# A change to a kernel

A Trainium2 kernel in raw Bass. Each change is traced through the code before it is run; then its result is given, and at the end why.

## The inputs

From the reference program:

~~~python
D_MODEL = 1024
BATCH = 1
SEQ = 512
DEPTH = 1
CHUNK = 64
MEM_LEN = 256
EPS = 1e-6
NEG = -1e30
FOX_HEAD_DIM = 64
D_FOX = 3 * D_MODEL // 4
FOX_HEADS = D_FOX // FOX_HEAD_DIM
Q_BLOCK = 128
D_S5 = 3 * D_MODEL // 4
S5_GROUP = 16
S5_GROUPS = D_S5 // S5_GROUP
S5_STATE = 64
D_MEM = D_MODEL // 2
MEM_HEADS = 4
MEM_HEAD_DIM = D_MEM // MEM_HEADS
N_BRANCH = 3
IN_SIZES = (D_FOX, D_FOX, D_FOX, FOX_HEADS, D_FOX,
            D_S5, D_S5,
            D_MEM, D_MEM,
            N_BRANCH * D_MODEL)
N_IN = sum(IN_SIZES)
DEPTH_2 = 2
HEAD_DIM = 64
A_Q_HEADS = 8
A_KV_HEADS = 2
B_GROUPS = ((128, 1), (512, 4), (2048, 16))
B_HEADS = 4
N_B = len(B_GROUPS)
D_FF = 4 * D_MODEL
GRID_W = 64
ROPE_THETA = 10000.0
A_Q_W = A_Q_HEADS * HEAD_DIM
A_KV_W = A_KV_HEADS * HEAD_DIM
B_W = B_HEADS * HEAD_DIM
IN_SIZES_2 = [A_Q_W, A_KV_W, A_KV_W] + [B_W] * (3 * N_B) + [D_MODEL, D_MODEL]
IN_W = sum(IN_SIZES_2)
IN_SPLITS = [int(v) for v in np.cumsum(IN_SIZES_2)[:-1]]
def setup_inputs(seed=0):
    out = dict(first_inputs(seed))
    for name, value in second_inputs(seed + 1).items():
        if name != "x":
            out[name + "_2"] = value
    return out
def setup_inputs(seed=0):
    import zlib
    import numpy as np
    out = dict(_drawn_inputs(seed))
    spreads = {}
    factors = {'g_norm': 8.0,
     'g_mem_norm': 8.0,
     'g_final': 2.84,
     'b_merge': 8.0,
     'lam_re': 64.0,
     'lam_im': 64.0,
     'log_step': 64.0,
     's5_b_re': 64.0,
     's5_b_im': 64.0,
     's5_c_re': 64.0,
     's5_c_im': 64.0,
     'b_glu': 8.0,
     'g_mix_2': 5.105,
     'q_norm_a_2': 8.0,
     'k_norm_a_2': 8.0,
     'q_norm_b_2': 8.0,
     'k_norm_b_2': 8.0}
    for name, (base, spread) in spreads.items():
        noise = np.random.default_rng([zlib.crc32(name.encode()), seed]).standard_normal(out[name].shape)
        drawn = base * np.exp(spread * noise) if base else spread * noise
        out[name] = __import__('jax').numpy.asarray(drawn.astype(out[name].dtype))
    for name, factor in factors.items():
        out[name] = (out[name] * factor).astype(out[name].dtype)
    return out
~~~

## The kernel

This version passes the check below. Parts that the changes do not touch are left out, as marked.

~~~python
import itertools
import math
import numpy as np
import concourse.bass as bass
from concourse import mybir
F32 = mybir.dt.float32
F32R = mybir.dt.float32r
I32 = mybir.dt.int32
ALU = mybir.AluOpType
ACT = mybir.ActivationFunctionType
AX_X = mybir.AxisListType.X
P = 128
# ... lines 13 to 15 left out
KD = D // P
# ... lines 17 to 45 left out
        self.sem = sem
        self.total = 0
class Stage:
    def __init__(self, K, entry, tensor_entry):
        self.K = K
# ... lines 51 to 73 left out
class Kit:
    def __init__(self, nc):
# ... lines 76 to 78 left out
        self.done = {}
# ... lines 80 to 90 left out
    def sig(self, name):
        if name not in self.signals:
            self.signals[name] = Signal(self.nc.alloc_semaphore(name))
        return self.signals[name]
# ... lines 95 to 102 left out
        for engine, signal in last.items():
# ... lines 104 to 133 left out
            engine.wait_ge(self.sig("half_split").sem, self.position[(key[0], min(key[1], 1))] + 1)
    def weight_used(self, key, sem, value):
        if key[1] is None:
            self.done[key[0]] = (sem, value)
# ... lines 138 to 140 left out
def load_weights(K, sp):
    for i, (src, _, _, _) in enumerate(K.slabs):
        for turn in K.sync_turns.get(i, ()):
            turn(sp)
        if i >= SLOTS:
            j = i - SLOTS
            if K.slabs[j][3]:
                sp.wait_ge(K.sig("half_split").sem, K.position[(j, 1)] + 1)
            else:
                sp.wait_ge(*K.done[j])
# ... lines 151 to 163 left out
def split_weights(K, pool):
# ... lines 165 to 183 left out
    for j in range(2, len(K.half_at)):
# ... lines 185 to 196 left out
        if i == K.first["f"] and c == 1:
# ... lines 198 to 205 left out
def plan_slabs(K, T):
    halves = 0
    landed = [0] * SLOTS
    K.first = {}
    def add(name, w, rows, col0, cols, split=True, part=None, pairs=False, width=SLAB_W, below=None):
        nonlocal halves
        for c in range(0, cols, width):
# ... lines 213 to 228 left out
            K.first.setdefault(name, len(K.slabs))
# ... lines 230 to 236 left out
    K.ada_after = {}
    K.ada_order = []
    K.ada_slab = {}
    n_ada = [0, 0]
    def ada(l, half=1):
# ... lines 242 to 247 left out
        K.ada_after[key] = len(K.slabs)
        K.ada_slab[len(K.slabs)] = (l, i)
        K.ada_order.append((l, i))
        K.done[len(K.slabs)] = (K.sig("ada_scaled").sem, l * 24 + i + 1)
# ... lines 252 to 285 left out
    for l in range(LAYERS):
# ... lines 287 to 299 left out
        for what, kg in FF_ORDER:
            for c in range(4):
                if what == 1:
                    add(f"ff1{l}{kg}{c}", T["w_ff1_2"][l], dm, 0, FF, part=4 * kg + c)
# ... lines 304 to 309 left out
    K.half_at = {h: key for key, h in K.position.items()}
# ... lines 311 to 347 left out
def tiles_stage(K, tiles, banks, act=None, dve=None, act_on=None, after=None, entry=None, arriving=None, tensor_entry=None, act_lead=4,
                also=None, ahead=None, ada_bank=7, late=None, entry_at=None, waits=None, ada_lead=2, ada_lag=3, back=None, done=0):
    nc, ps = K.nc, K.ps
    made, taken, between = (K.sig(s) for s in ("tile_made", "tile_taken", "act_to_dve"))
    m0, t0, b0 = made.total, taken.total, between.total
    after = after or {}
# ... lines 354 to 371 left out
    bufs = (ada_bank if ada else 8) // banks
    both = act is not None and dve is not None
# ... lines 374 to 378 left out
    with K.stage(entry, arriving[2] if arriving else tensor_entry) as block:
        @block.tensor
        def _(pe):
# ... lines 382 to 392 left out
            first = 0
            if arriving is not None:
                first = 2 + done
                size = len(tiles[0])
                per = 1 if tiles[0][0][5][1] is None else 3
                for j in range(0, size, per):
                    pe.wait_ge(arriving[0].sem, arriving[1] + max(j // per + 1, arriving[3]))
                    for n in range(done, done + 2):
# ... lines 401 to 404 left out
            for n, t in enumerate(tiles):
                if n < first:
# ... lines 407 to 412 left out
                if n in after:
                    pe.wait_ge(taken.sem, t0 + after[n] + 1)
# ... lines 415 to 419 left out
                for s in ada.get(n - ada_lag, []):
                    ada_sum(K, pe, s, ada_bank)
                if back is not None and n - 1 >= back.first:
                    back.turn(pe, n - 1, t0)
            if late is None:
                for s in rest:
                    ada_sum(K, pe, s, ada_bank)
            if back is not None:
                back.turn(pe, N - 1, t0)
        if act is None and (ada or also is not None):
            @block.scalar
            def _(e):
                for n in range(N):
                    for s in ada.get(n, []):
                        ada_scale(K, e, s)
                    if also is not None:
                        also(e, n)
        if act is not None:
            @block.scalar
            def _(e):
                j = 0
                for n in range(N):
# ... lines 442 to 449 left out
                    if also is not None:
                        also(e, n)
                    if back is not None and n >= back.first:
                        back.copy(e, n)
        if dve is not None:
            @block.vector
            def _(e):
                for n in range(N):
                    if ahead is not None:
                        ahead(e, n)
                    early = ada.get(n, []) if n == 0 and arriving is not None else []
# ... lines 461 to 466 left out
                    for s in ada.get(n - ada_lag, []):
                        ada_take(K, e, s, ada_bank)
# ... lines 469 to 471 left out
                if late is None:
                    for s in rest:
                        ada_take(K, e, s, ada_bank)
# ... lines 475 to 478 left out
        K.close(scalar=between)
    n_ada = sum(len(x) for x in ada.values())
    K.sig("ada_taken").total += n_ada
    K.close(tensor=made, vector=taken)
    if n_ada:
        K.close(ada=K.sig("ada_taken"))
class TurnBack:
    def __init__(self, K, first, banks):
        self.K, self.first, self.banks = K, first, banks
        self.turned, self.copied = K.sig("out_turned"), K.sig("out_copied")
        K.xo = K.region("xo", [P, TT, D], 0)
    def turn(self, pe, n, t0):
        K, m = self.K, n - self.first
# ... lines 492 to 497 left out
    def copy(self, e, n):
        K, m = self.K, n - self.first
# ... lines 500 to 502 left out
class Stream:
    def __init__(self, K, tiles, banks, take, arriving=None, also=None):
        self.K, self.tiles, self.banks, self.take_one = K, tiles, banks, take
        self.arriving, self.also = arriving, also
# ... lines 507 to 518 left out
    def feed(self, pe, upto):
        K = self.K
        while self.fed < upto:
            n = self.whole(self.fed)
            j = self.fed - (self.ends[n - 1] if n else 0)
            if self.arriving is not None and n < 2:
                k, x = divmod(self.fed, 6)
                n, j = x // 3, 3 * k + x % 3
                if x == 0:
# ... lines 528 to 533 left out
                    pe.wait_ge(self.arriving[0].sem, self.arriving[1] + k + 1)
# ... lines 535 to 539 left out
            if key not in self.seen and (self.arriving is None or n >= 2):
# ... lines 541 to 547 left out
    def take(self, e, upto):
        while self.took < self.whole(upto):
# ... lines 550 to 553 left out
            if self.also is not None:
                self.also(e, n)
def products(bank, rows, cols, pairs, key):
    return [(bank, rows, cols, a, b, key, i == 0, i == len(pairs) - 1) for i, (a, b) in enumerate(pairs)]
def column_tiles(K, slab0, n_tiles, kt, rhs, n=SEQ, bank=0):
    out = []
    for m in range(n_tiles):
        s = slab0
        for _ in range(m // 2):
            s = K.next_slab(s)
        c = (m % 2) * P
        if K.slabs[s][3]:
            hi, lo = K.half(s, m % 2)
            rh, rl = rhs
            pairs = [p for k in range(kt) for p in ((hi[:, k, :], rh[:, k, 0:n]), (hi[:, k, :], rl[:, k, 0:n]),
                                                    (lo[:, k, :], rh[:, k, 0:n]))]
            out.append(products(bank, P, (0, n), pairs, (s, m % 2)))
        else:
            w = K.slot(s)
            out.append(products(bank, P, (0, n), [(w[:, k, c:c + P], rhs[:, k, 0:n]) for k in range(kt)], (s, None)))
    return out
# ... lines 575 to 596 left out
class Unnormed:
    def __init__(self, K, src, gain):
        self.K, self.src, self.gain = K, src, gain
# ... lines 600 to 603 left out
    def round_up(self, e, k):
        K = self.K
        K.nc.scalar.activation(K.hT[0][:, k, :], self.src[:, k, :], ACT.Copy, scale=self.gain[:, k:k + 1]
                               ).then_inc(self.high.sem, 1)
    def low_part(self, e, k):
        K = self.K
        e.wait_ge(self.high.sem, self.base + k + 1)
        K.nc.vector.scalar_tensor_tensor(K.hT[1][:, k, :], self.src[:, k, :], self.gain[:, k:k + 1],
                                         K.hT[0][:, k, :].bitcast(F32), ALU.mult, ALU.subtract).then_inc(self.low.sem, 1)
def norm_stage(K, src, gain, dst, shift, sums, last, unnormed, tiles, places, made, take, twice=None):
    nc, v, ps = K.nc, K.nc.vector, K.ps
    tile_banks, turn_bank, root_bank, shift_bank, other_bank, chunk_banks = places
    K.rms_count += 1
    c = K.rms_count
    outer_rstd = K.region(f"outer_rstd{c}", [P, SEQ], 53248)
    rstd = K.region(f"rstd{c}", [P, SEQ], 55296)
    if chunk_banks is None:
        in_sbuf = K.region(f"normed{c}", [P, 2, SEQ], 57344)
        tmp = [in_sbuf[:, k, :] for k in range(2)]
    else:
        tmp = [ps[:, k, :] for k in chunk_banks]
    nar = K.narrow
    turned, root, inverted, spread, copied, scaled, high, low, used = (K.sig(s) for s in (
        "sums_turned", "root_ready", "root_inverted", "rstd_spread", "rstd_copied", "norm_scaled", "norm_high",
        "norm_low", "unnormed_used"))
    t0, o0, i0, w0, c0, s0, h0, l0, u0 = (g.total for g in (turned, root, inverted, spread, copied, scaled, high, low, used))
    taken, outer = K.sig("tile_taken"), K.sig("outer_normed")
    made0 = made.total
    if twice is None:
        with K.stage({}) as block:
            @block.scalar
            def _(e):
                nc.scalar.activation(nar[:, 6, 0:1], K.eps[:, 0:1], ACT.Sqrt)
    with K.stage(tensor_entry={}) as block:
        @block.tensor
        def _(pe):
            def products_of(k):
                pe.wait_ge(unnormed.low.sem, unnormed.base + k + 1)
                for n, t in enumerate(tiles):
                    if k == 0:
                        K.weight_here(pe, t[0][5])
                    for x in range(3 * k, 3 * k + 3):
                        _, rows, cols, lhsT, rhs, _, start, stop = t[x]
                        ins = nc.tensor.matmul(ps[0:rows, tile_banks[n], cols[0]:cols[1]], lhsT, rhs, start=start, stop=stop)
                ins.then_inc(used.sem, 1)
            def shift_of(n, k):
                for x in (3 * k, 3 * k + 2):
                    ins = nc.tensor.matmul(ps[:, shift_bank, 2 * n:2 * n + 2], tiles[n][x][3], K.shift_two[:, k, :],
                                           start=x == 0, stop=x == 3 * KD - 1)
                if (n, k) == (len(tiles) - 1, KD - 1):
                    ins.then_inc(made.sem, len(tiles))
            def turn(bank, parts):
                for t in range(TT):
                    for n, x in enumerate(parts):
                        ins = nc.tensor.matmul(ps[:, bank, t:t + 1], x[:, t * P:(t + 1) * P], K.ones[:, 0:1],
                                               start=n == 0, stop=n == len(parts) - 1)
                ins.then_inc(turned.sem, 1)
            def spread_root(bank, row):
                for t in range(TT):
                    ins = nc.tensor.transpose(ps[:, bank, t * P:(t + 1) * P], nar[:, row, t:t + 1].broadcast_to([P, P]),
                                              K.ident)
                ins.then_inc(spread.sem, 1)
            pe.wait_ge(taken.sem, taken.total - 2)
            for k in range(KD):
                products_of(k)
                if twice is not None:
                    squared, summed = twice[0]
                    for h in (2 * k, 2 * k + 1):
                        shift_of(h // KD, h % KD)
                    if k == 1:
                        pe.wait_ge(taken.sem, taken.total)
                        pe.wait_ge(summed.sem, summed.total)
                        pe.wait_ge(squared.sem, squared.total - 1)
                        turn(turn_bank, (sums, last))
                    if k == 3:
                        pe.wait_ge(inverted.sem, i0 + 1)
                        spread_root(root_bank, 4)
                    if k == 4:
                        pe.wait_ge(squared.sem, squared.total)
                        turn(other_bank, (twice[3], twice[4]))
                    if k == 6:
# ... lines 685 to 695 stand in the diff
                pe.wait_ge(copied.sem, c0 + 1)
        @block.scalar
        def _(e):
            unnormed.round_up(e, KD - 1)
            e.wait_ge(turned.sem, t0 + 1)
            if twice is not None:
                nc.scalar.activation(nar[:, 3, :], ps[:, turn_bank, 0:TT], ACT.Sqrt, bias=K.eps_squared, scale=1.0 / D
                                     ).then_inc(root.sem, 1)
                e.wait_ge(turned.sem, t0 + 2)
                nc.scalar.activation(nar[:, 0, :], ps[:, other_bank, 0:TT], ACT.Sqrt, bias=K.eps[:, 0:1], scale=1.0 / D
                                     ).then_inc(root.sem, 1)
            else:
                nc.scalar.activation(nar[:, 3, :], ps[:, turn_bank, 0:TT], ACT.Sqrt, bias=K.eps[:, 0:1], scale=1.0 / D
                                     ).then_inc(root.sem, 1)
            def round_up(k):
                e.wait_ge(scaled.sem, s0 + k + 1)
                e.wait_ge(used.sem, u0 + k + 1)
                nc.scalar.activation(dst[0][:, k, :], tmp[k % 2], ACT.Identity, bias=shift[:, k:k + 1]
                                     ).then_inc(high.sem, 1)
            for k in range(KD):
                round_up(k)
                if k == 1 and twice is not None:
                    e.wait_ge(spread.sem, w0 + 2)
                    nc.scalar.activation(outer_rstd[:, :], ps[:, other_bank, :], ACT.Copy).then_inc(copied.sem, 1)
        @block.vector
        def _(e):
            unnormed.low_part(e, KD - 1)
            e.wait_ge(root.sem, o0 + 1)
            v.reciprocal(nar[:, 4, :], nar[:, 3, :]).then_inc(inverted.sem, 1)
            def low_part(k):
                e.wait_ge(high.sem, h0 + k + 1)
                v.scalar_tensor_tensor(dst[1][:, k, :], tmp[k % 2], shift[:, k:k + 1], dst[0][:, k, :].bitcast(F32),
                                       ALU.add, ALU.subtract).then_inc(low.sem, 1)
            e.wait_ge(spread.sem, w0 + 1)
            for k in range(KD):
                if k >= 2:
                    e.wait_ge(low.sem, l0 + k - 1)
                v.scalar_tensor_tensor(tmp[k % 2], src[:, k, :], gain[:, k:k + 1],
                                       ps[:, root_bank, :], ALU.mult, ALU.mult).then_inc(scaled.sem, 1)
                if k == 0 and twice is not None:
                    e.wait_ge(root.sem, o0 + 2)
                    v.reciprocal(nar[:, 1, :], nar[:, 0, :]).then_inc(inverted.sem, 1)
                if k >= 1:
                    low_part(k - 1)
            low_part(KD - 1)
            K.link(e, "dve_step", v.tensor_copy(rstd[:, :], ps[:, root_bank, :]))
            e.wait_ge(made.sem, made0 + len(tiles))
            for n in range(len(tiles)):
                K.link(e, "dve_step", v.tensor_reduce(K.shift_of[:, n:n + 1], ps[:, shift_bank, 2 * n:2 * n + 2], AX_X, ALU.add))
                take(e, n, ps[:, tile_banks[n], :], rstd[:, :])
            if twice is not None:
                e.wait_ge(copied.sem, c0 + 1)
                for k in range(KD):
                    ins = v.scalar_tensor_tensor(twice[2][:, k, :], src[:, k, :], twice[1][:, k:k + 1], outer_rstd[:, :],
                                                 ALU.mult, ALU.mult)
                ins.then_inc(outer.sem, 1)
    n = 0 if twice is None else 1
    turned.total += 1 + n
    root.total += 1 + n
    inverted.total += 1 + n
    spread.total += 1 + n
    copied.total += n
    scaled.total += KD
    high.total += KD
    low.total += KD
    used.total += KD
    K.close(tensor=spread)
    before = dict(K.last)
    K.close(scalar=high, vector=low)
    if twice is not None:
        outer.total += 1
        K.close(vector=outer)
    return low, l0, before, 1
def attention_stage(K, steps, probs, turned, first_slab, stream=None, paces=None, beside=None):
    nc, ps = K.nc, K.ps
    names = ("scores_made", "max_made", "exp_made", "sum_inverted", "probs_made", "probs_turned", "turned_copied",
             "values_made", "values_copied")
    S, M, X, I, Q, T, C, V, N = (K.sig(s) for s in names)
    s0, mm0, x0, i0, q0, t0, c0, v0, n0 = (g.total for g in (S, M, X, I, Q, T, C, V, N))
    U = len(steps)
# ... lines 776 to 822 left out
    with K.stage() as block:
# ... lines 824 to 886 left out
        def _(e):
            for i in range(U + LAG + 1):
                if stream is not None:
                    stream.take(e, paces[i])
                if i < U:
# ... lines 892 to 897 left out
                    for u in range(2):
                        nc.scalar.activation(probs[i % P_BUFS][:, u, 0:w], s_view(i, u, w), ACT.Exp,
                                             bias=K.negmax[:, i % 4, u:u + 1],
# ... lines 901 to 923 left out
        def _(e):
            for i in range(U + LAG + 2):
# ... lines 926 to 933 left out
                if i < U:
# ... lines 935 to 942 left out
                    if st["bias"] is not None:
                        for u in range(2):
                            x = nc.vector.tensor_tensor_reduce(
                                out=s_view(i, u, w), in0=s_view(i, u, w), in1=st["bias"](u), scale=1.0, scalar=-3e38,
# ... lines 947 to 973 left out
    K.close(tensor=V, scalar=C, vector=N)
def wide_attention_stage(K, steps, probs, turned, stream, paces):
    nc, ps = K.nc, K.ps
    names = ("scores_made", "max_made", "exp_made", "sum_inverted", "probs_made", "probs_turned", "turned_copied",
             "values_made", "values_copied")
    S, M, X, I, Q, T, C, V, N = (K.sig(s) for s in names)
# ... lines 980 to 984 left out
    with K.stage() as block:
# ... lines 986 to 1025 left out
        def _(e):
            for i in range(U + 1):
# ... lines 1028 to 1036 left out
                if i < U:
# ... lines 1038 to 1040 left out
                    for u in range(2):
                        nc.scalar.activation(probs[i % 3][:, u, 0:W], scores_of(u), ACT.Exp, bias=K.negmax[:, i % 4, u:u + 1],
# ... lines 1043 to 1046 left out
        def _(e):
            for i in range(U + 1):
# ... lines 1049 to 1056 left out
                if i < U:
                    st = steps[i]
                    e.wait_ge(S.sem, s0 + i + 1)
                    for u in range(2):
                        x = nc.vector.tensor_tensor_reduce(
                            out=scores_of(u), in0=scores_of(u), in1=st["bias"](u), scale=1.0, scalar=-3e38,
# ... lines 1063 to 1075 left out
    K.close(tensor=V, scalar=C, vector=N)
# ... lines 1077 to 1103 left out
def s5_stages(K, T, arriving):
# ... lines 1105 to 1159 left out
    K.fox = dict(qA=qA, kA=kA, vS=vS, forget=forget, causal=causal, memn=memn, here=here, load_forget=load_forget)
    bb1, bb2 = B1, B2
    ps = K.ps
# ... lines 1163 to 1176 left out
    K.sync_turns[K.first["u"] + SLOTS] = [load_parameters]
    tiles = []
    for name in ("u", "gs", "q", "k"):
        tiles += column_tiles(K, K.first[name], 6, KD, K.hT)
    tiles += [[m[:5] + ((K.first["f"], 2),) + m[6:] for m in t] for t in column_tiles(K, K.first["f"], 1, KD, K.hT)]
    for i in range(3):
        tiles += token_tiles(K, K.first["v"] + i, K.hT)
# ... lines 1184 to 1191 left out
    def take(e, n, ps):
# ... lines 1193 to 1199 left out
        if n == F_N:
            return nc.scalar.activation(flog, ps[0:FOX_H, :], ACT.Identity, bias=K.b_forget[:, 0:1])
# ... lines 1202 to 1212 left out
    def also(e, n):
# ... lines 1214 to 1229 left out
    stream = Stream(K, tiles, [6 + n % 2 for n in range(len(tiles))], take, arriving, also)
# ... lines 1231 to 1287 left out
    slab0 = K.first["u"]
    K.sync_turns[slab0 + 6] = [first_turn]
    slab_at = lambda x: slab0 + (x // 48 if x < 600 else 13 + (x - 600) // 96)
    for n in range(PARTS):
        K.sync_turns.setdefault(min(slab_at(out_at[n]) + 3, K.first["glu_z0"] + (n == PARTS - 1)), []).append(
            lambda sp, n=n: next_turn(sp, n))
    K.sync_turns.setdefault(K.first["glu_z0"] + 1, []).append(lambda sp: load_y(sp, PARTS - 1))
    K.sync_turns.setdefault(K.first["glu_z2"] + 1, []).append(spread_forget)
    before = dict(K.last)
    part = lambda n: slice(n * G6, (n + 1) * G6)
    shape2 = [P, G6, NC5]
    with K.stage(before, arriving[2]) as block:
# ... lines 1300 to 1361 left out
        def _(e):
# ... lines 1363 to 1375 left out
            def make_sines(n):
# ... lines 1377 to 1382 left out
                nc.scalar.activation(cosj[n % 2][:, :, :], half[:, :, :], ACT.Copy, bias=1.0, scale=-1.0
# ... lines 1384 to 1439 left out
            nc.scalar.activation(fw[:, 2, :], fw[:, 2, :], ACT.Ln, bias=K.one[0:FOX_H, 0:1]).then_inc(ln.sem, 1)
# ... lines 1441 to 1614 left out
    K.close(vector=d_done, tensor=stream.made, scalar=gelu)
    arriving = (gelu, 0, {}, 1)
    tiles = []
    for i in range(3):
        tiles += column_tiles(K, K.first[f"glu_z{i}"], 2, 6, yP)
    th = [R("glu_tmp", [P, SEQ], 83968)[:, :], K.xT[:, 7, :]]
    gated = K.y_s5
    def glu_act(e, n, ps):
        nc.scalar.activation(gated[:, n, :], K.gate[:, n, :], ACT.Tanh, scale=0.5)
        return nc.scalar.activation(th[n % 2], ps[:, 0, :], ACT.Tanh, bias=K.half_b_glu[:, n:n + 1], scale=0.5)
# ... lines 1625 to 1630 left out
    tiles_stage(K, tiles, 1, act=glu_act, dve=glu_dve, arriving=arriving, act_lead=2, ada_lead=0)
def turn_tiles(src_of, n_tiles, blocks):
    return [[(0, P, b * P, src_of(n, b), None, None, True, True) for b in range(blocks)] for n in range(n_tiles)]
def load_stage(K, T):
    nc, R, ps = K.nc, K.region, K.ps
# ... lines 1636 to 1641 left out
    nar, dst = K.narrow, K.hT
# ... lines 1643 to 1653 left out
    K.g_norm, K.g_mem_norm, K.g_final = col("g_norm", 8), col("g_mem_norm", 8), col("g_final", 8)
    K.s5_d = col("s5_d", 6)
    K.g_mix = [col("g_mix_2", 8, 8 * l) for l in range(LAYERS)]
    K.g_mlp = [col("g_mlp_2", 8, 8 * l) for l in range(LAYERS)]
    K.c_col = col("c_2", 8)
    K.b_ada = [K.cols[:, 1, 48 * l:48 * l + 48] for l in range(LAYERS)]
# ... lines 1660 to 1664 left out
    with K.stage() as block:
# ... lines 1666 to 1696 left out
        def _(e):
# ... lines 1698 to 1706 left out
            nc.scalar.activation(nar[:, 3, :], nar[:, 0, :], ACT.Sqrt, bias=K.eps[:, 0:1], scale=1.0 / D
# ... lines 1708 to 1762 left out
    K.close(loads=ld, tensor=spread, xdve=by_dve, xact=by_act, cols=cols)
    arriving = (low, 0, dict(K.last), 1)
    K.close(scalar=high, vector=low)
# ... lines 1766 to 1776 left out
    K.close(vector=ha, scalar=si)
    return arriving
def fox_stages(K, T):
    nc, R, ps = K.nc, K.region, K.ps
# ... lines 1781 to 1784 left out
    K.ident_half = ident_half[:, :]
    K.qm = [K.xT[:, 6, :], K.xT[:, 7, :]] + [R(f"qm{i}", [P, SEQ], 36864 + 2048 * i)[:, :] for i in range(2)]
    K.memT = R("memT", [P, KD, MEM], 40960)
# ... lines 1788 to 1800 left out
    K.mk = R("mk", [P, MEM_H, MEM], 0)
    K.mv = R("mv", [P, 2, 512], 12288)
    scored = K.sig("scores_made")
    scored0 = scored.total
    tiles = column_tiles(K, K.first["gf"], 6, KD, K.hT) + column_tiles(K, K.first["qm"], 4, KD, K.hT)
    tiles += column_tiles(K, K.first["mk"], 4, KD, K.memT, n=MEM)
    for i in range(2):
        s = K.first["mv"] + i
# ... lines 1809 to 1815 left out
    before = dict(K.last)
    with K.stage(before, {}) as block:
# ... lines 1818 to 1832 left out
        def _(e):
# ... lines 1834 to 1841 left out
            nc.scalar.activation(nar[:, 8, 0:2], nar[:, 7, 0:2], ACT.Sqrt, bias=K.eps[:, 0:1], scale=1.0 / D
# ... lines 1843 to 1866 left out
    K.close(tensor=turned, scalar=scaled, vector=copied, store=stored, loads=K.sig("fox_loaded"))
# ... lines 1868 to 1870 left out
    for m in range(FOX_H // 2):
        for i in range(TT):
# ... lines 1873 to 1876 left out
            def bias(u, m=m, w=w):
# ... lines 1878 to 1885 left out
            steps.append(dict(width=w, chunks=[(c, min(256, w - c)) for c in range(0, w, 256)], scores=scores,
                              bias=bias, diagonal=causal_half[:, :], values=values,
# ... lines 1888 to 1909 left out
    attention_stage(K, steps, [probs[:, k] for k in range(3)], [turned[:, k] for k in range(2)], K.first["gf"], stream,
# ... lines 1911 to 1915 left out
    K.close(stream=stream.taken, fox_gate=gated)
# ... lines 1917 to 1920 left out
def mem_stages(K, T):
# ... lines 1922 to 1927 left out
    back = K.sig("y_s5_back")
    with K.stage() as block:
        @block.scalar
        def _(e):
            e.dma_start(K.y_s5[:, :, :], K.scratch_y.rearrange("(t p) n -> p t n", p=P)).then_inc(back.sem, 16)
    back.total += 16
    gm = R("gm", [P, 4, SEQ], 53248)
    stream = Stream(K, column_tiles(K, K.first["gm"], 4, KD, K.hT), [(6, 5, 7)[n % 3] for n in range(4)],
# ... lines 1936 to 1944 left out
    for h in range(MEM_H):
        for i in range(0, TT, 2):
# ... lines 1947 to 1950 left out
            steps.append(dict(width=MEM, chunks=[(0, MEM)], scores=scores, bias=None, diagonal=None, values=values,
# ... lines 1952 to 1954 left out
    attention_stage(K, steps, [probs[:, k] for k in range(3)], [turned[:, k] for k in range(2)], K.first["gm"], stream,
                    [24 + 6 * i for i in range(9)] + [84, 96, 96])
    K.close(stream=stream.taken)
    before = dict(K.last)
# ... lines 1959 to 1972 left out
    K.close(vector=gated, scalar=tanh)
# ... lines 1974 to 1984 left out
    def split_fox_and_s5(pool):
# ... lines 1986 to 1988 left out
        pool.wait_ge(back.sem, back.total)
# ... lines 1990 to 2007 left out
    K.close(vector=mem_split, scalar=mem_rounded)
    K.turn_before(K.position[(K.first["merge00g"], 0)], split_fox_and_s5)
# ... lines 2010 to 2012 left out
def merge_tiles(K, branches, n_pairs, names):
    tiles = []
    for mp in range(n_pairs):
        for b, (highs, lows, _, _) in enumerate(branches):
            g, p = names(mp, b)
            ga = column_tiles(K, g, 2, KD, K.hT)
# ... lines 2019 to 2024 left out
def merge_stage(K, branches, names, bias, merged, tmp, parts, tensor_entry):
# ... lines 2026 to 2031 left out
    def act(e, n, ps):
# ... lines 2033 to 2035 left out
        return nc.scalar.activation(tmp[:, n % 4, 0, :], ps[:, 0, :], ACT.Tanh, bias=bias[:, KD * b + m:KD * b + m + 1],
# ... lines 2037 to 2051 left out
    tiles_stage(K, merge_tiles(K, branches, 4, names), 2, act=act, dve=dve, tensor_entry={}, entry_at=(2, tensor_entry),
                waits=waits, ada_lag=2)
    made = K.sig("tile_made")
# ... lines 2055 to 2060 left out
def block_one(K, T, arriving):
    nc, R = K.nc, K.region
    v = nc.vector
    K.y_s5 = R("y_s5", [P, 6, SEQ], 87552)
    K.y_fox = R("y_fox", [P, 6, SEQ], 75264)
    K.y_mem = R("y_mem", [P, 4, SEQ], 67072)
    s5_stages(K, T, arriving)
    fox_stages(K, T)
    before, branches = mem_stages(K, T)
# ... lines 2070 to 2073 left out
    merge_stage(K, branches,
                lambda mp, b: (K.first[f"merge{mp}{b}g"], K.first[f"merge{mp}{b}p"]), K.half_b_merge, merged, tmp, split, before)
    K.close(x_back=K.sig("x_back"))
# ... lines 2077 to 2087 left out
    def out_squares(e, n):
        if n == 0:
            K.link(e, "act_step", nc.scalar.activation(K.g_both, K.g_final, ACT.Square))
            K.link(e, "act_step", nc.scalar.activation(K.g_both, K.g_both, ACT.Sqrt, bias=K.eps[:, 0:1]))
# ... lines 2092 to 2111 left out
    tiles_stage(K, column_tiles(K, K.first["out"], KD, KD, split), 1, dve=out_dve, also=out_squares, ahead=first_gains,
                arriving=(added, merged0 + 16, {}, 6))
    squared.total += 2 * KD
    summed.total += KD - 2
    K.outer = (xq, unnormed, (squared, summed), sums, [square[:, (KD - 1) % 2, x, :] for x in range(2)])
QK = {0: 0, 1: 0, 2: 1, 3: 2, 4: 3, 6: 4, 7: 5, 9: 6, 10: 7}
def qkv_stage(K, l, rope, gn, arriving, gates_scaled, beside=None):
# ... lines 2119 to 2130 left out
    before = dict(K.last)
# ... lines 2132 to 2144 left out
    first = K.first[f"qkv{l}"]
    names = ("qkv_made", "qkv_squared", "qkv_summed", "qkv_root", "qkv_scaled", "qkv_done",
             "qkv_v_taken")
    MA, SQ, SU, RO, SC, DO, VT = (K.sig(s) for s in names)
# ... lines 2149 to 2153 left out
    for x in range(24):
        K.weight_used((first + x // 2, x % 2), MA.sem, b["qkv_made"] + x + 1)
    with K.stage(before, arriving[2]) as block:
        @block.tensor
        def _(pe):
            for g in range(6):
# ... lines 2160 to 2166 left out
                for x in range(4):
                    slab, c = first + 2 * g + x // 2, x % 2
                    K.weight_here(pe, (slab, c))
                    hi, lo = K.half(slab, c)
                    for y in range(2):
                        k = 2 * x + y
                        if g == 0:
                            pe.wait_ge(arriving[0].sem, arriving[1] + k + 1)
                        if g == 0 and beside is not None and k < KD // 2:
                            if k == 0:
                                K.weight_here(pe, beside[0][0][5])
                            for j in (2 * k, 2 * k + 1):
                                pe.wait_ge(arriving[0].sem, arriving[1] + j + 1)
# ... lines 2180 to 2183 left out
                        for t in range(TT):
                            out = K.ps[:, 4 - g % 2 * 4 + t, :]
                            xh, xl = (h[:, k, t * P:(t + 1) * P] for h in K.hT)
# ... lines 2187 to 2194 left out
        def _(e):
            if beside is not None:
                beside[3](e, K.ps[:, beside[1], :])
            for i in range(12):
# ... lines 2199 to 2202 left out
                if i in QK:
# ... lines 2204 to 2208 left out
                    nc.scalar.activation(small[:, q % 2, 1, 0:4 * heads(i)], small[:, q % 2, 0, 0:4 * heads(i)],
                                         ACT.Sqrt, bias=K.eps[:, 0:1], scale=1.0 / HD).then_inc(RO.sem, 1)
# ... lines 2211 to 2259 left out
    K.tok, K.pairs, K.av, K.bv = tok, pairs, av, bv
    K.close(tensor=MA, scalar=VT, vector=DO)
def turn_stage(K, turn, stream, paces, turn_gates, gates_turned):
    nc, ps = K.nc, K.ps
    made, acted, taken = (K.sig(s) for s in ("turn_made", "turn_acted", "turn_taken"))
    m0, a0, t0 = made.total, acted.total, taken.total
    SC, DO, VT = (K.sig(s) for s in ("qkv_scaled", "qkv_done", "qkv_v_taken"))
    done = DO.total - 9
    BUFS, ACTED = 5, 5
    entry = {**K.last, "vector": (DO.sem, DO.total - 2)}
    with K.stage(entry, tensor_entry={}) as block:
        @block.tensor
        def _(pe):
# ... lines 2273 to 2277 left out
            for n, (src, _, after) in enumerate(turn):
                pe.wait_ge(DO.sem, done + after)
# ... lines 2280 to 2308 left out
    K.close(tensor=made, scalar=acted, vector=taken)
# ... lines 2310 to 2312 left out
    K.rope = rope, gn
# ... lines 2314 to 2332 left out
def layer(K, T, l):
# ... lines 2334 to 2339 left out
    K.close(gains=ga)
    gate_slab = K.first[f"m{l}0ga"]
    first_gates, gates_made, gates_scaled = column_tiles(K, gate_slab, 2, KD, K.hT), K.sig("first_gates_made"), K.sig("first_gates_scaled")
# ... lines 2343 to 2345 left out
    def scale_gates(e, n, ps, rstd):
        v.tensor_tensor(scaled_gates[n][:, :], ps, rstd, ALU.mult)
        v.tensor_scalar(K.half_shift[:, n:n + 1], K.shift_of[:, n:n + 1], 0.5, None, ALU.mult).then_inc(gates_scaled.sem, 1)
    if l == 0:
        places = ((1, 2), 4, 0, 3, 5, None)
        xq, unnormed, squared, sums, last = K.outer
        arriving = norm_stage(K, xq, gains[:, 3, :], K.hT, ada[:, 0:8], sums[1], last[1], unnormed, first_gates, places,
                              gates_made, scale_gates, (squared, K.g_final, K.xT, sums[0], last[0]))
    else:
        places = ((1,), 4, 0, 3, None, None)
        arriving = norm_stage(K, K.xT, gains[:, 0, :], K.hT, ada[:, 0:8], K.sums, K.square_last, K.unnormed, first_gates[:1],
# ... lines 2357 to 2370 left out
    qkv_stage(K, l, rope, gn, arriving, (gates_scaled.sem, gates_scaled.total), beside)
# ... lines 2372 to 2379 left out
    tiles = []
    for mp in range(4):
        for b in "ab":
            if mp or b == "b":
                tiles += column_tiles(K, K.first[f"m{l}{mp}g{b}"], 2, KD, K.hT)
# ... lines 2385 to 2387 left out
    def turn_gates(e):
        e.wait_ge(gates_scaled.sem, gates_scaled.total)
        for n in range(2):
            shift = {"bias": K.half_shift[:, n:n + 1]} if n < ahead else {}
# ... lines 2392 to 2417 left out
    for j in range(4):
        for i in range(TT):
# ... lines 2420 to 2424 left out
            steps.append(dict(width=SEQ, chunks=[(0, 256), (256, 256)], scores=scores, bias=None, diagonal=None,
# ... lines 2426 to 2429 left out
    K.close(loads=ml)
# ... lines 2431 to 2449 left out
    K.turn_before(K.half_of[K.first[f"m{l}0p"]], split_ya)
# ... lines 2451 to 2456 left out
    for h in range(B_H // 2):
        for i in range(TT):
# ... lines 2459 to 2463 left out
            def bias(u, i=i):
# ... lines 2465 to 2468 left out
            steps.append(dict(width=768, chunks=[(0, 256), (256, 256), (SEQ, P), (SEQ + P, P)], scores=scores,
                              bias=bias, diagonal=None, values=values, place=place, whole=whole, apart=True,
# ... lines 2471 to 2477 left out
            e.wait_ge(copied.sem, copied.total)
            high_part(5)
        @block.vector
        def _(e):
            for k in (4, 5):
                low_part(e, k)
    ah.total += 4
    al.total += 4
    yh.total += 2
    yl.total += 2
    K.close(stream=stream.taken)
    mixed = R(f"mixed{l}", [P, 2, 2, SEQ], 26624)
    split = (R(f"mixed_high{l}", [P, KD, SEQ], 10240, F32R), R(f"mixed_low{l}", [P, KD, SEQ], 65536, F32R))
    xs_made, xh, xl, xb = K.sig("tile_taken"), K.sig("mixed_rounded"), K.sig("mixed_split"), K.sig("x_back")
    gated, xh0, xl0 = xs_made.total, xh.total, xl.total
    def mixed_low(e, m):
        e.wait_ge(xh.sem, xh0 + m + 1)
        v.tensor_tensor(split[1][:, m, :], mixed[:, m % 2, 0, :], split[0][:, m, :].bitcast(F32), ALU.subtract
                        ).then_inc(xl.sem, 1)
    def mix_dve(e, m, ps):
        x, y = mixed[:, m % 2, 0, :], mixed[:, m % 2, 1, :]
        if m >= 2:
            e.wait_ge(xl.sem, xl0 + m - 1)
        v.scalar_tensor_tensor(x, gate_of(m, 0), 1.0, ps[:, 0, :], ALU.add, ALU.mult)
        K.link(e, "dve_step", v.scalar_tensor_tensor(y, gate_of(m, 1), 1.0, ps[:, 1, :], ALU.add, ALU.mult))
        if m >= 1:
            mixed_low(e, m - 1)
        return v.tensor_tensor(x, x, y, ALU.add)
    def mix_high(e, m):
        e.wait_ge(xs_made.sem, gated + m + 1)
        nc.scalar.activation(split[0][:, m, :], mixed[:, m % 2, 0, :], ACT.Copy).then_inc(xh.sem, 1)
        if m == 3:
            e.dma_start(K.xT[:, :, :], sx).then_inc(xb.sem, 16)
    tiles = []
    for m in range(KD):
        slab = K.first[f"m{l}{m // 2}p"]
        hi, lo = K.half(slab, m % 2)
        pairs = [p for k in range(6) for p in ((hi[:, k, :], highs[k]), (hi[:, k, :], lows[k]), (lo[:, k, :], highs[k]))]
        tiles.append(products(0, P, (0, SEQ), pairs[:12], (slab, m % 2)) + products(1, P, (0, SEQ), pairs[12:], (slab, m % 2)))
    before = dict(K.last)
    tiles_stage(K, tiles, 2, dve=mix_dve, also=mix_high, tensor_entry={x: y for x, y in before.items() if x != "stream"},
                entry_at=(3, {"stream": before["stream"]}), waits={(0, 0): (al.sem, al0 + 4), (0, 12): (yl.sem, yl0 + 2)})
    with K.stage({}) as block:
        @block.vector
        def _(e):
            mixed_low(e, KD - 1)
    xh.total += KD
    xl.total += KD
    xb.total += 16
    K.close(x_back=xb, vector=xl, scalar=xh)
    def residual(m, ps, gate):
        return v.scalar_tensor_tensor(K.xT[:, m, :], ps[:, 0, :], gate[:, m:m + 1], K.xT[:, m, :], ALU.mult, ALU.add)
    K.sums = R(f"squares_summed{l}", [P, SEQ], 97664)[:, :]
    square = R(f"squared{l}", [P, 2, SEQ], 84992)
    K.square_last = square[:, 0, :]
    def out_dve(e, n, ps):
        K.link(e, "dve_step", residual(n, ps, gains[:, 2, :]))
        return add_square(K, e, K.xT[:, n, :], n, square[:, 0, :])
    unnormed = Unnormed(K, K.xT, gains[:, 1, :])
    added = K.sig("tile_taken")
    added0 = added.total
    def mlp_gain(e, n):
        if n == 0:
            if l == 0:
                taken = K.sig("ada_taken")
                e.wait_ge(taken.sem, 20)
            K.link(e, "gains_ready", v.scalar_tensor_tensor(gains[:, 1, :], ada[:, 32:40], 1.0, K.g_mlp[l], ALU.add, ALU.mult))
            factors_ahead(K, e, ada[:, 24:32])
        else:
            unnormed.low_part(e, n - 1)
    def out_high(e, n):
        if n < KD - 1:
            e.wait_ge(added.sem, added0 + n + 1)
            unnormed.round_up(e, n)
    tiles_stage(K, column_tiles(K, K.first[f"out{l}"], KD, KD, split), 1, dve=out_dve, also=out_high, ahead=mlp_gain,
                arriving=(xl, xl0, before, 5))
    K.close(gains=ga)
    rel = R(f"relu{l}", [P, 4, SEQ], 65536)
    first_scaled = K.sig("first_hidden_scaled")
    scaled0 = first_scaled.total
# ... lines 2558 to 2566 stand in the diff
    tiles, place, after, ended, made = [], [], {}, {}, 0
    for what, q in FF_ORDER:
        if what == 2:
            after[len(tiles)] = ended[q]
        for c in range(4):
            x = K.hT if what == 1 else [h[:, q % 2] for h in hid]
            tiles += column_tiles(K, K.first[f"ff{what}{l}{q}{c}"], 2, KD, x)
            for m in (2 * c, 2 * c + 1):
# ... lines 2575 to 2586 stand in the diff
        if what == 2:
            x = residual(m, ps, ada[:, 40:48])
            if q < 3 or l == LAYERS - 1:
                return x
            K.link(e, "dve_step", x)
            return add_square(K, e, K.xT[:, m, :], m, square[:, 0, :])
        sq, r = square[:, j % 2, :], rel[:, j % 4, :]
        hi, lo = (h[:, q % 2, m, :] for h in hid)
        K.link(e, "dve_step", v.tensor_tensor(sq, r, r, ALU.mult))
        K.link(e, "dve_step", v.tensor_copy(hi, sq))
        return v.tensor_tensor(lo, sq, hi.bitcast(F32), ALU.subtract)
    if l + 1 < LAYERS:
        K.unnormed = Unnormed(K, K.xT, gains[:, 0, :])
    hidden0 = added.total
    def next_gains(e, n):
        if l + 1 < LAYERS and n == last_eight:
            mix_gains(K, e, l + 1)
        elif l + 1 < LAYERS and n > last_eight:
            K.unnormed.low_part(e, n - 1 - last_eight)
    def next_high(e, n):
        if l + 1 < LAYERS and last_eight <= n < len(tiles) - 1:
            e.wait_ge(added.sem, hidden0 + n + 1)
# ... lines 2609 to 2615 stand in the diff
    with K.stage({}) as block:
        @block.sync
        def _(sp):
            for a, b in ((0, 2), (2, 4), (4, 6), (6, 7), (7, 8)):
                sp.wait_ge(copied.sem, b)
                sp.dma_start(by_residue[:, :, a * P:b * P], K.xo[:, :, a * P:b * P]).then_inc(st.sem, 16)
            sp.wait_ge(st.sem, 16 * 5)
def build(nc, T, out):
    K = Kit(nc)
    K.const = nc.alloc_sbuf_tensor("const", [P, 3 * P + 64], F32)
    K.ident, K.ones, K.swap = (K.const[:, i * P:(i + 1) * P] for i in range(3))
    K.counts = K.const[:, 3 * P:3 * P + 64]
    K.cols = nc.alloc_sbuf_tensor("cols", [P, 2, P], F32)
    K.eps = nc.alloc_sbuf_tensor("eps", [P, 1], F32)
    K.one = K.ones[:, 0:1]
    K.b_forget = nc.alloc_sbuf_tensor("b_forget_col", [FOX_H, 1], F32)
    K.half_b_glu = nc.alloc_sbuf_tensor("half_b_glu", [P, 6], F32)
    K.half_b_merge = nc.alloc_sbuf_tensor("half_b_merge", [P, 24], F32)
    K.c_act = nc.alloc_sbuf_tensor("c_act", [P, KD], F32)
    K.ada = nc.alloc_sbuf_tensor("ada", [P, LAYERS, 48], F32)
    K.ada_acc = nc.alloc_sbuf_tensor("ada_acc", [P, 2, SLAB_W], F32)
    K.gains = nc.alloc_sbuf_tensor("gains", [P, 4, KD], F32)
    K.narrow = nc.alloc_sbuf_tensor("narrow", [P, 14, TT], F32)
    K.ada_col = K.narrow[:, 13, :].rearrange("p (a b) -> p a b", a=2)
    K.shift_of, K.half_shift = K.narrow[:, 2, 0:2], K.narrow[:, 2, 2:4]
    K.g_both = K.narrow[:, 10:12, :].rearrange("p a b -> p (a b)")
    K.eps_squared = K.narrow[:, 12, 0:1]
    K.rowsum = nc.alloc_sbuf_tensor("rowsum", [P, 4, 2], F32)
    K.rowrec = nc.alloc_sbuf_tensor("rowrec", [P, 4, 2], F32)
    small_at = nc.sbuf_base
    K.small = nc.alloc_sbuf_tensor("small", [P, 2, 4, 16], F32)
    if nc.sbuf_base - small_at != 4 * 2 * 4 * 16:
        raise ValueError(f"small's place: {small_at} to {nc.sbuf_base}")
    K.shift_two = nc.alloc_sbuf_tensor_at("shift_two", [P, KD, 2], F32R, offset=small_at + 4 * 3 * 16)
    K.negmax = nc.alloc_sbuf_tensor("negmax", [P, 4, 2], F32)
    K.rowmax = nc.alloc_sbuf_tensor("rowmax", [P, 4, 2], F32)
    x_at = nc.sbuf_base
    K.xT = nc.alloc_sbuf_tensor("xT", [P, KD, SEQ], F32)
    x_end = nc.sbuf_base
    if x_end - x_at != 4 * KD * SEQ:
        raise ValueError(f"x's place: {x_at} to {x_end}")
    K.x_high = nc.alloc_sbuf_tensor_at("x_high", [P, KD, SEQ], F32R, offset=x_at)
    K.hT = tuple(nc.alloc_sbuf_tensor(f"hT_{x}", [P, KD, SEQ], F32R) for x in ("high", "low"))
    K.ring = nc.alloc_sbuf_tensor("ring", [P, SLOTS, SLAB], F32)
    K.ring_hi, K.ring_lo = (nc.alloc_sbuf_tensor(f"ring_{x}", [P, 2, KD, SLAB_W], F32R) for x in ("high", "low"))
    K.ps = nc.alloc_psum_tensor("ps", [P, 8, 512], F32)
    base = (nc.sbuf_base + 63) // 64 * 64
    K.scratch_u = nc.dram_tensor("scratch_u", (768, SEQ), F32, kind="Internal").ap()
    K.gate = K.xT[:, 0:6, :]
    K.scratch_x = nc.dram_tensor("scratch_x", (D, SEQ), F32, kind="Internal").ap()
    K.scratch_q = nc.dram_tensor("scratch_q", (768, SEQ), F32, kind="Internal").ap()
    K.scratch_k = nc.dram_tensor("scratch_k", (768, SEQ), F32, kind="Internal").ap()
    K.scratch_v = nc.dram_tensor("scratch_v", (SEQ, 768), F32, kind="Internal").ap()
    K.scratch_f = nc.dram_tensor("scratch_f", (FOX_H, SEQ), F32, kind="Internal").ap()
    K.scratch_y = nc.dram_tensor("scratch_y", (768, SEQ), F32, kind="Internal").ap()
    def region(name, shape, offset, dtype=F32):
        return nc.alloc_sbuf_tensor_at(name, shape, dtype, offset=base + offset)
    K.region = region
    plan_slabs(K, T)
    with nc.Block(no_gpsimd_drain=True) as block:
        K.block = block
        block_one(K, T, load_stage(K, T))
        for l in range(LAYERS):
            layer(K, T, l)
        @block.sync
        def _(sp):
            load_weights(K, sp)
        @block.gpsimd
        def _(pool):
            split_weights(K, pool)
        store_stage(K, out)
def constants():
    p = np.arange(P)
    swap = np.zeros((P, P), np.float32)
    swap[P5:, :P5] = np.eye(P5)
    swap[:P5, P5:] = -np.eye(P5)
    counts = np.broadcast_to(np.arange(64, dtype=np.float32), (P, 64))
    causal = np.where(p[None, :] <= p[:, None], 0.0, NEG).astype(np.float32)
    main = np.concatenate([np.eye(P), np.ones((P, P)), swap, counts], 1).astype(np.float32)
    def cos_sin(pos, dim):
# ... lines 2696 to 2734 left out
~~~

## The check

Each version is built for the chip and then run in the instruction-level simulator with its race detector on. The run must end, and the outputs must be finite and agree with the reference within bounds. A version can fail by a data race, a semaphore race, a deadlock, NaN or inf, wrong values, a read of memory that it has not written, or a refusal by the build. The simulator fills memory that was never written with NaN and refuses most reads of bytes that still belong to an earlier tile.

## Change 1, to the kernel above

~~~diff
--- before.py
+++ after.py
@@ -685,11 +685,12 @@
                         pe.wait_ge(inverted.sem, i0 + 2)
                         spread_root(other_bank, 1)
                 else:
-                    shift_of(0, k)
-                    if k == 2:
+                    for h in range(len(tiles) * k, len(tiles) * (k + 1)):
+                        shift_of(h // KD, h % KD)
+                    if k == (2 if len(tiles) == 1 else 1):
                         pe.wait_ge(taken.sem, taken.total)
                         turn(turn_bank, (sums, last))
-                    if k == 4:
+                    if k == (4 if len(tiles) == 1 else 2):
                         pe.wait_ge(inverted.sem, i0 + 1)
                         spread_root(root_bank, 4)
             if twice is not None:
@@ -2558,9 +2559,9 @@
     def scale_first(e, n, ps, rstd):
         v.tensor_tensor(rel[:, n, :], ps, rstd, ALU.mult).then_inc(first_scaled.sem, 1)
     arriving = norm_stage(K, K.xT, gains[:, 1, :], K.hT, ada[:, 24:32], K.sums, K.square_last, unnormed,
-                          column_tiles(K, K.first[f"ff1{l}00"], 1, KD, K.hT), ((0,), 4, 7, 5, None, (3, 6)), K.sig("tile_made"),
+                          column_tiles(K, K.first[f"ff1{l}00"], 2, KD, K.hT), ((0, 1), 4, 7, 5, None, (3, 6)), K.sig("tile_made"),
                           scale_first)
-    first_scaled.total += 1
+    first_scaled.total += 2
     if l + 1 < LAYERS:
         rope_loads(K, T, l + 1)
     hid = [R(f"hidden_{x}{l}", [P, 2, KD, SEQ], i * 32768, F32R) for i, x in enumerate(("high", "low"))]
@@ -2575,12 +2576,12 @@
                 place.append((what, q, m, made))
                 made += what == 1
         ended[q] = len(tiles) - 1
-    after[5] = 0
+    after[5] = 1
     last_eight = len(tiles) - KD
     def ff_act(e, n, ps):
-        if n == 0:
-            e.wait_ge(first_scaled.sem, scaled0 + 1)
-            return nc.scalar.activation(rel[:, 0, :], rel[:, 0, :], ACT.Relu, bias=K.shift_of[:, 0:1])
+        if n < 2:
+            e.wait_ge(first_scaled.sem, scaled0 + n + 1)
+            return nc.scalar.activation(rel[:, n, :], rel[:, n, :], ACT.Relu, bias=K.shift_of[:, n:n + 1])
         return nc.scalar.activation(rel[:, place[n][3] % 4, :], ps[:, 0, :], ACT.Relu)
     def ff_dve(e, n, ps):
         what, q, m, j = place[n]
@@ -2609,7 +2610,7 @@
             K.unnormed.round_up(e, n - last_eight)
     back = TurnBack(K, len(tiles) - KD, (7, 6)) if l == LAYERS - 1 else None
     tiles_stage(K, tiles, 1, act=ff_act, dve=ff_dve, act_on=lambda n: place[n][0] == 1, after=after, ahead=next_gains,
-                also=next_high, done=1, arriving=arriving, ada_bank=7 if back is None else 6, back=back)
+                also=next_high, done=2, arriving=arriving, ada_bank=7 if back is None else 6, back=back)
 def store_stage(K, out):
     st, copied = K.sig("stored"), K.sig("out_copied")
     by_residue = out[0].rearrange("(i j) d -> i j d", j=4)
~~~

### Trace

1. The diff, in order.
- `norm_stage`, single-norm branch: `shift_of(0, k)` becomes a loop over `h` in `len(tiles)*k .. len(tiles)*(k+1)-1`. The turn moves to k == 1 and the root spread to k == 2 when there are two tiles.
- MLP norm call: `column_tiles(..., 2, ...)`, tile banks `(0, 1)`; turn 4, root 7, shift 5, chunk banks `(3, 6)` stay. `first_scaled.total` grows by 2.
- `after[5]` goes from 0 to 1. `ff_act` handles n = 0 and 1 from `rel[:, n, :]` with `shift_of[:, n:n+1]`.
- FF `tiles_stage`: `done=2` instead of 1.

2. Shift loop with two tiles. k = 0 gives h = 0, 1, which is (0,0), (0,1). k = 3 gives (0,6), (0,7). k = 4 gives (1,0), (1,1). k = 7 gives (1,6), (1,7). Do the two groups in bank 5 clear each other's written bits? Group 0 (columns 0:2) has its last matmul at k = 3, before group 1 (columns 2:4) issues `start=x == 0` at k = 4. The Trainium skill's PSUM page says the clear removes bits and not data, so the finished columns 0:2 survive. With one tile, h = k, which is the old order.

3. Is the made count consistent? `(n, k) == (len(tiles) - 1, KD - 1)` is met at h = 15, after `products_of(7)`, and adds 2. The vector engine waits for `made0 + 2`. Matmuls complete in program order per the skill's TensorE page, so both product tiles and both shift groups are complete there. The FF stage with `done=2` needs exactly these two credits.

4. Weights: do the halves of slab `ff1{l}00` block PE at k = 0? Both tiles have m // 2 = 0, so the keys are (s, 0) and (s, 1), two halves of one slab. The hi/lo ring holds 2 halves; (s, 1) needs only the half two positions earlier, used by the out stage's last tile. No printed wait makes it depend on the norm.

5. Banks at entry. PE starts after `taken.total - 2`, so out tiles 0 to 5 are taken, freeing banks 0, 1 and 5. The turn at k = 1 first waits for `taken.total`, which also covers bank 7 before the spread at k = 2.

6. Does the earlier spread cycle? PE k = 1 increments `turned`. Scalar has only `unnormed.round_up(e, 7)` before its wait, then increments `root`. Vector has `unnormed.low_part(e, 7)`, then `inverted`. Neither needs PE's k = 2, so `inverted` reaches i0+1. Later writes of `dst[0][:, k, :]` wait for `used` u0+k+1, and the low writes follow `high`; normed values cannot overtake the products' reads.

7. `scale_first` for n = 1 writes `rel[:, 1, :]`, bytes 67584 to 69632 of the region, over `mixed_low`. The out matmuls that read it are complete by `taken.total`. It reads bank 1 and `rstd`, whose copy is linked. `first_scaled` rises to scaled0+1 then +2, and `ff_act(1)` waits for scaled0+2. `shift_of[:, 1:2]` is reduced and linked before that increment. Operands have one PSUM tensor at most.

8. Now `done=2` in the FF stage. The lines are `first = 2 + done`, giving 4, and
`pe.wait_ge(arriving[0].sem, arriving[1] + max(j // per + 1, arriving[3]))`
`for n in range(done, done + 2):`
Tiles 2 and 3 are therefore the pair fed k by k while the norm still produces chunks; formerly they were 1 and 2. `arriving` is `(low, l0, before, 1)`, so at j = 0 PE waits only for low l0+1.

9. Which banks do tiles 2 and 3 write? `bufs = (ada_bank if ada else 8) // banks` is 8, 7 or 6 with `banks` = 1. The indexing line is left out, but precomputed tiles 0 and 1 sit in banks 0 and 1, and `after[5]` guards tile 5 against the shift columns of bank 5. Both fit bank n % bufs. Tile 3 then takes bank 3.

10. Is bank 3 still in use? In this norm `tmp = [ps[:, k, :] for k in chunk_banks]`, so tmp[0] is bank 3 and tmp[1] is bank 6. By hand, on vector:
- k = 0 writes bank 3.
- k = 1 writes bank 6, then `low_part(0)` reads bank 3 and raises low to l0+1.
- k = 2 waits for low l0+1, its own increment, and writes bank 3.
- `round_up(2)` on scalar reads bank 3, then `low_part(2)` reads it.
- k = 4 and k = 6 use bank 3 again.

PE passes its wait at the same low l0+1 and issues k = 0 matmuls of tile 2 (bank 2), then tile 3 (bank 3, all 128 partitions). At k = 1 (low l0+2) it writes bank 3 again, and so on.

11. Does stage entry hold PE back? `tensor_entry` is `arriving[2]`, the `before` dict copied after `K.close(tensor=spread)` and prior to `K.close(scalar=high, vector=low)`. It carries no wait on this norm's final high or low. PE itself waits for `copied` only at c0+1, in the `twice` branch. `after` has 5 and the second-product starts, not 3, and is tested in the later loop which skips n < first = 4. Lines 401 to 404 are not printed; no printed argument gives them a wait for bank 3.

12. What protected bank 3 earlier? With tiles 1 and 2 in the arriving loop, tile 3 was issued only after that loop had waited for low l0+8, when every chunk had been read. Banks 1 and 2 hold no chunk. Bank 6 is still protected this way, since tile 6 follows the loop. Bank 3 is not.

13. `after[5] = 1` covers the second shift reduction: tile 1 is taken after both reduces. That part closes.

14. Weighing. The new ownership of banks 0 and 1, the counts and the shift groups hold up. The certain fault is tile 3's accumulation in bank 3 beside vector writes and scalar/vector reads of tmp[0] for k = 2, 4, 6, with nothing ordering them, in the first layer's MLP already. The skill's PSUM page treats such an overlap of two engines on one bank and quadrant as a collision. Values would suffer too, but the race detector should meet the unordered pair first. The forecast is a data race on PSUM bank 3.

Verdict before the run: it fails with a data race (chance of passing: 4 in 100).

### Result

The version failed with a data race.

~~~text
PsumBankConflict: PSUM bank conflict (core 0): PE WRITE(ps) and the earlier Activation READ(ps) both use PSUM bank 3, partitions 0-31, and nothing orders them: the earlier instruction is Activation instruction #711 and engine PE is only synchronized with Activation instructions through #707.
Prior Instruction I-9941 : ACT Activation wait:S[unnormed_used]>=13 out=[dt.float32r@hT_high_set+2048:[[4096, 128], [1, 512]]] in=[dt.float32@ps_set+1536:[[4096, 128], [1, 512]], dt.float32@ada_set+28:[[96, 128], [1, 1]], 1, 0] func=ActivationFunctionType.Identity  update:S[norm_high]++1
Current Instruction I-10031 :  PE Matmult wait:S[half_split]>=162 out=[dt.float32@ps_set+1536:[[4096, 128], [1, 512]]] in=[dt.float32r@hT_high_set:[[4096, 128], [1, 512]], dt.float32r@ring_high_set+128:[[4096, 128], [1, 128]]] start_tensor_calc=True stop_tensor_calc=False tile_size=(128, 128) tile_position=(0, 0) 
~~~

## Trying a fix

Steps 10 and 12 found it: Activation #711 is `round_up(4)` (bank 3, `unnormed_used` >= 13), the PE matmul is tile 3 at k = 0, set off by `done=2`. The repair can give the even chunk a bank outside tiles 0 to 3; turn bank 4 is finished with by then.

~~~diff
--- before.py
+++ after.py
@@ -2560,5 +2560,5 @@
         v.tensor_tensor(rel[:, n, :], ps, rstd, ALU.mult).then_inc(first_scaled.sem, 1)
     arriving = norm_stage(K, K.xT, gains[:, 1, :], K.hT, ada[:, 24:32], K.sums, K.square_last, unnormed,
-                          column_tiles(K, K.first[f"ff1{l}00"], 2, KD, K.hT), ((0, 1), 4, 7, 5, None, (3, 6)), K.sig("tile_made"),
+                          column_tiles(K, K.first[f"ff1{l}00"], 2, KD, K.hT), ((0, 1), 4, 7, 5, None, (4, 6)), K.sig("tile_made"),
                           scale_first)
     first_scaled.total += 2
~~~

Vector first writes bank 4 after its wait for `root`, which follows the scalar read of the turned sums; PE does not turn again in this norm. Tile 4, likely in bank 4, follows the arriving loop's wait for low l0+8, so every chunk has been read. The remaining risk is a hidden second fault: with `first` now 4, the left-out lines may skip the sum that `ada_lag` 3 places at n = 3. A pass is still more likely. Chance of passing: 77 in 100.

The patched version passed the check.

The pass confirms bank 4 as a home for the even chunk, and the skipped `ada_lag` sum that the forecast feared from left-out lines did not show. The patch cures the fault: all of the change stays, no wait is added, and the early products of tiles 2 and 3 may still overlap the norm. That tile 4 goes to bank 4 rests on left-out lines, but by the printed loop every tile after 3 is issued only after the wait for low `l0 + 8`. It was not run on a chip.

## Why change 1 failed

The deciding rule, from the message and the Trainium skill's PSUM page, is that two engines' accesses to one bank and quadrant must be ordered, whichever tile or scratch they belong to. Before the change only tiles 1 and 2 were fed early, and tile 3 came after the wait for low `l0 + 8`. By that page, overlapping accesses on a chip raise `PSUM_COLLISION` and colliding reads mostly return wrong data.

The trace in hindsight. The forecast was right. Steps 8 to 10 and 12 decided it, and step 14 named the first layer's MLP and chunk 4 among its candidates.

Step 4 is false in "The hi/lo ring holds 2 halves". `ring_high` has 4096 elements per partition (the message's row step), and a column half is 8 * 128 = 1024, so it has room for four. Its "two positions earlier" rests on left-out splitting lines.

Step 5's bank-by-bank account of the out stage also rests on left-out lines, since `bufs` may be 8 or 7 there. Step 9 inferred tile 3's bank from `n % bufs`; the message settles it as bank 3. The result also settles step 11's doubt about the unprinted lines 401 to 404: they give no ordering for bank 3.

The patched version's pass bears out steps 2 to 7 and 13 as to the outcome: the new counts, shift groups and `after[5]` needed no mending.

To carry over. When a change raises how many tiles are precomputed and so shifts which tiles are fed chunk by chunk, list the PSUM banks of the newly early tiles against every bank the producing stage still uses as scratch, and find the wait that covers the last scratch access, read or write.
